# Moving the weight-residual splits and the gate accumulation from the Pool engine to the Vector engine for the merge, GLU, Fourier and output stages

A Trainium2 kernel in raw Bass, reviewed for correctness before it was run.

## The reference

~~~python
import math
import jax, jax.numpy as jnp
from jax import lax
import numpy as np
D_MODEL = 2048
BATCH = 1
SEQ = 512
DEPTH = 1
CTX_LEN = 256
GRID_W = 64
W_CONV = 1024
CONV_K = 3
SSM_H = 16
SSM_P = 64
W_SSM = 1024
SSM_G = W_SSM // SSM_H
W_FFT = 1024
FFT_GROUPS = 4
FFT_GW = W_FFT // FFT_GROUPS
N_BRANCH = 3
RMS_EPS = 1e-6
U_OFF = 4 * W_CONV
IN_WIDTH = 4 * W_CONV + 2 * W_SSM + 2 * W_FFT + N_BRANCH * D_MODEL
kernel_name = "hybrid_conv_s5_fnet_parallel_dit_block"
def _split_proj(p):
    idx = [W_CONV, 2 * W_CONV, 3 * W_CONV, 4 * W_CONV,
           4 * W_CONV + W_SSM, 4 * W_CONV + 2 * W_SSM,
           4 * W_CONV + 2 * W_SSM + W_FFT, 4 * W_CONV + 2 * W_SSM + 2 * W_FFT]
    return jnp.split(p, idx, axis=-1)
def _rmsnorm(x, g):
    x32 = x.astype(jnp.float32)
    y = x32 * lax.rsqrt(jnp.mean(x32 * x32, axis=-1, keepdims=True) + RMS_EPS)
    return (y * g.astype(jnp.float32)).astype(x.dtype)
def _short_conv(v, w):
    ch = v.shape[-1]
    return lax.conv_general_dilated(
        v, w[:, None, :].astype(v.dtype), window_strides=(1,), padding=((1, 1),),
        dimension_numbers=('NWC', 'WIO', 'NWC'), feature_group_count=ch)
def _conv_branch(xa, ba, ca, za, w, on_grid):
    v = ca * xa
    if on_grid:
        bn, t, ch = v.shape
        rows = t // GRID_W
        y = _short_conv(v.reshape(bn * rows, GRID_W, ch), w).reshape(bn, t, ch)
    else:
        y = _short_conv(v, w)
    return ba * y * jax.nn.silu(za)
def _fourier_mix(f):
    bn, t, _ = f.shape
    fg = f.astype(jnp.float32).reshape(bn, t, FFT_GROUPS, FFT_GW)
    y = jnp.fft.fft2(fg, axes=(1, 3), norm='ortho').real
    return y.reshape(bn, t, W_FFT).astype(f.dtype)
def _zoh(lam_re, lam_im, log_dt, b_re, b_im):
    lam_re = lam_re.astype(jnp.float32)
    lam_im = lam_im.astype(jnp.float32)
    b_re = b_re.astype(jnp.float32)
    b_im = b_im.astype(jnp.float32)
    dt = jnp.exp(log_dt.astype(jnp.float32))[:, None]
    mag = jnp.exp(lam_re * dt)
    ang = lam_im * dt
    a_re = mag * jnp.cos(ang)
    a_im = mag * jnp.sin(ang)
    n_re = a_re - 1.0
    n_im = a_im
    den = lam_re * lam_re + lam_im * lam_im
    q_re = (n_re * lam_re + n_im * lam_im) / den
    q_im = (n_im * lam_re - n_re * lam_im) / den
    bb_re = q_re[..., None] * b_re - q_im[..., None] * b_im
    bb_im = q_re[..., None] * b_im + q_im[..., None] * b_re
    return a_re, a_im, bb_re, bb_im
def _combine(e1, e2):
    a1r, a1i, b1r, b1i = e1
    a2r, a2i, b2r, b2i = e2
    return (a2r * a1r - a2i * a1i,
            a2r * a1i + a2i * a1r,
            a2r * b1r - a2i * b1i + b2r,
            a2r * b1i + a2i * b1r + b2i)
def _scan_states(u_g, a_re, a_im, bb_re, bb_im, h0, reverse):
    s_re = jnp.einsum('btgh,gph->btgp', u_g, bb_re)
    s_im = jnp.einsum('btgh,gph->btgp', u_g, bb_im)
    if h0 is not None:
        h_re, h_im = h0
        edge = -1 if reverse else 0
        s_re = s_re.at[:, edge].add(a_re * h_re - a_im * h_im)
        s_im = s_im.at[:, edge].add(a_re * h_im + a_im * h_re)
    t = u_g.shape[1]
    ar = jnp.broadcast_to(a_re, (1, t) + a_re.shape)
    ai = jnp.broadcast_to(a_im, (1, t) + a_im.shape)
    _, _, x_re, x_im = lax.associative_scan(_combine, (ar, ai, s_re, s_im), reverse=reverse, axis=1)
    return x_re, x_im
def _readout(x_re, x_im, c_re, c_im):
    y = (jnp.einsum('btgp,ghp->btgh', x_re, c_re.astype(jnp.float32))
         - jnp.einsum('btgp,ghp->btgh', x_im, c_im.astype(jnp.float32)))
    return y.reshape(y.shape[0], y.shape[1], W_SSM)
def _branches_out(s, parts, y_ssm, on_grid, gate, conv_w, ssm_d, glu_wa, glu_wb,
                  fourier_w, proj_a, proj_b, proj_c, w_out, g_post):
    xa, ba, ca, za, u, zb, f, zc, gl = parts
    ya = _conv_branch(xa, ba, ca, za, conv_w, on_grid) @ proj_a
    y = y_ssm.astype(u.dtype) + ssm_d * u
    y = jax.nn.gelu(y)
    y = (y @ glu_wa) * jax.nn.sigmoid(y @ glu_wb) * jax.nn.silu(zb)
    yb = y @ proj_b
    yc = ((_fourier_mix(f) @ fourier_w) * jax.nn.silu(zc)) @ proj_c
    g = jax.nn.sigmoid(gl).reshape(gl.shape[:-1] + (N_BRANCH, D_MODEL))
    m = g[..., 0, :] * ya + g[..., 1, :] * yb + g[..., 2, :] * yc
    o = m @ w_out
    return s + gate * _rmsnorm(o, g_post)
def setup_inputs(seed: int = 0) -> dict:
    key = jax.random.key(seed)
    ks = jax.random.split(key, 26)
    f32 = jnp.float32
    nrm = lambda k, shape, std: jax.random.normal(k, shape, f32) * std
    inp = {}
    inp['x'] = nrm(ks[0], (BATCH, SEQ, D_MODEL), 1.0)
    inp['c'] = nrm(ks[1], (BATCH, D_MODEL), 1.0)
    inp['ctx'] = nrm(ks[2], (BATCH, CTX_LEN, D_MODEL), 1.0)
    inp['c_ctx'] = nrm(ks[3], (D_MODEL,), 1.0)
    inp['w_ada'] = nrm(ks[4], (DEPTH, D_MODEL, 3 * D_MODEL), 0.5 * D_MODEL ** -0.5)
    inp['b_ada'] = nrm(ks[5], (DEPTH, 3 * D_MODEL), 0.01)
    inp['g_pre'] = 1.0 + nrm(ks[6], (DEPTH, D_MODEL), 0.02)
    inp['g_post'] = 1.0 + nrm(ks[7], (DEPTH, D_MODEL), 0.02)
    inp['w_in'] = nrm(ks[8], (DEPTH, D_MODEL, IN_WIDTH), D_MODEL ** -0.5)
    inp['conv_w'] = nrm(ks[9], (DEPTH, CONV_K, W_CONV), CONV_K ** -0.5)
    inp['ssm_lam_re'] = -0.5 + nrm(ks[10], (DEPTH, 2, SSM_G, SSM_P), 0.01)
    inp['ssm_lam_im'] = (math.pi * jnp.arange(SSM_P, dtype=f32)
                         + nrm(ks[11], (DEPTH, 2, SSM_G, SSM_P), 0.01))
    inp['ssm_log_dt'] = jax.random.uniform(ks[12], (DEPTH, 2, SSM_G), f32,
                                           minval=math.log(1e-3), maxval=math.log(1e-1))
    inp['ssm_b_re'] = nrm(ks[13], (DEPTH, 2, SSM_G, SSM_P, SSM_H), (2 * SSM_H) ** -0.5)
    inp['ssm_b_im'] = nrm(ks[14], (DEPTH, 2, SSM_G, SSM_P, SSM_H), (2 * SSM_H) ** -0.5)
    inp['ssm_c_re'] = nrm(ks[15], (DEPTH, 2, SSM_G, SSM_H, SSM_P), SSM_P ** -0.5)
    inp['ssm_c_im'] = nrm(ks[16], (DEPTH, 2, SSM_G, SSM_H, SSM_P), SSM_P ** -0.5)
    inp['ssm_d'] = nrm(ks[17], (DEPTH, W_SSM), 1.0)
    inp['glu_wa'] = nrm(ks[18], (DEPTH, W_SSM, W_SSM), W_SSM ** -0.5)
    inp['glu_wb'] = nrm(ks[19], (DEPTH, W_SSM, W_SSM), W_SSM ** -0.5)
    inp['fourier_w'] = nrm(ks[20], (DEPTH, W_FFT, W_FFT), W_FFT ** -0.5)
    inp['proj_a'] = nrm(ks[21], (DEPTH, W_CONV, D_MODEL), W_CONV ** -0.5)
    inp['proj_b'] = nrm(ks[22], (DEPTH, W_SSM, D_MODEL), W_SSM ** -0.5)
    inp['proj_c'] = nrm(ks[23], (DEPTH, W_FFT, D_MODEL), W_FFT ** -0.5)
    inp['w_out'] = nrm(ks[24], (DEPTH, D_MODEL, D_MODEL), D_MODEL ** -0.5)
    return inp
def reference(x, c, ctx, c_ctx, w_ada, b_ada, g_pre, g_post, w_in, conv_w,
              ssm_lam_re, ssm_lam_im, ssm_log_dt, ssm_b_re, ssm_b_im, ssm_c_re, ssm_c_im,
              ssm_d, glu_wa, glu_wb, fourier_w, proj_a, proj_b, proj_c, w_out):
    bn, t, _ = x.shape
    lc = ctx.shape[1]
    for l in range(DEPTH):
        last = l == DEPTH - 1
        mod_x = jax.nn.silu(c) @ w_ada[l] + b_ada[l]
        sh_x, sc_x, gt_x = jnp.split(mod_x[:, None, :], 3, axis=-1)
        mod_c = jax.nn.silu(c_ctx) @ w_ada[l] + b_ada[l]
        sh_c, sc_c, gt_c = jnp.split(mod_c, 3)
        h_x = _rmsnorm(x, g_pre[l]) * (1 + sc_x) + sh_x
        h_c = _rmsnorm(ctx, g_pre[l]) * (1 + sc_c) + sh_c
        parts_x = _split_proj(h_x @ w_in[l])
        if last:
            parts_c = None
            u_c = h_c @ w_in[l][:, U_OFF:U_OFF + W_SSM]
        else:
            parts_c = _split_proj(h_c @ w_in[l])
            u_c = parts_c[4]
        u_c_g = u_c.astype(jnp.float32).reshape(bn, lc, SSM_G, SSM_H)
        u_x_g = parts_x[4].astype(jnp.float32).reshape(bn, t, SSM_G, SSM_H)
        ys_x = []
        ys_c = []
        for d in range(2):
            rev = d == 1
            disc = _zoh(ssm_lam_re[l, d], ssm_lam_im[l, d], ssm_log_dt[l, d],
                        ssm_b_re[l, d], ssm_b_im[l, d])
            cr, ci = _scan_states(u_c_g, *disc, None, rev)
            edge = 0 if rev else -1
            h0 = (cr[:, edge], ci[:, edge])
            xr, xi = _scan_states(u_x_g, *disc, h0, rev)
            ys_x.append(_readout(xr, xi, ssm_c_re[l, d], ssm_c_im[l, d]))
            if not last:
                ys_c.append(_readout(cr, ci, ssm_c_re[l, d], ssm_c_im[l, d]))
        new_x = _branches_out(x, parts_x, ys_x[0] + ys_x[1], True, gt_x, conv_w[l], ssm_d[l],
                              glu_wa[l], glu_wb[l], fourier_w[l], proj_a[l], proj_b[l],
                              proj_c[l], w_out[l], g_post[l])
        if not last:
            ctx = _branches_out(ctx, parts_c, ys_c[0] + ys_c[1], False, gt_c, conv_w[l], ssm_d[l],
                                glu_wa[l], glu_wb[l], fourier_w[l], proj_a[l], proj_b[l],
                                proj_c[l], w_out[l], g_post[l])
        x = new_x
    return x
_drawn_inputs = setup_inputs
def setup_inputs(seed=0):
    import zlib
    import numpy as np
    out = dict(_drawn_inputs(seed))
    spreads = {}
    factors = {'ctx': 64.0,
     'c_ctx': 64.0,
     'b_ada': 4.727,
     'g_pre': 5.057,
     'g_post': 67.201,
     'ssm_lam_re': 64.0,
     'ssm_lam_im': 37.824,
     'ssm_log_dt': 44.936,
     'ssm_b_re': 55.168,
     'ssm_b_im': 54.864,
     'ssm_c_re': 54.632,
     'ssm_c_im': 52.896,
     'ssm_d': 4.103,
     'glu_wa': 3.598,
     'glu_wb': 5.848,
     'proj_b': 3.57,
     'fourier_w': 2.997,
     'proj_c': 2.998}
    for name, (base, spread) in spreads.items():
        noise = np.random.default_rng([zlib.crc32(name.encode()), seed]).standard_normal(out[name].shape)
        drawn = base * np.exp(spread * noise) if base else spread * noise
        out[name] = __import__('jax').numpy.asarray(drawn.astype(out[name].dtype))
    for name, factor in factors.items():
        out[name] = (out[name] * factor).astype(out[name].dtype)
    return out
~~~

## The kernel before

This version passed the check below.

Parts that the change does not touch are left out, as marked.

~~~python
import math
import numpy as np
import concourse.bass as bass
from concourse import mybir
F32 = mybir.dt.float32
F32R = mybir.dt.float32r
I32 = mybir.dt.int32
ALU = mybir.AluOpType
ACT = mybir.ActivationFunctionType
D = 2048
T = 512
TC = 256
GRID = 64
W = 1024
H, P, G = 16, 64, 64
FG, FGW = 4, 256
EPS = 1e-6
KD, KW = D // 128, W // 128
TT, CT = T // 128, TC // 128
L = 8
NC, NX = TC // L, T // L
NQ = NC + NX
TU = TC + T
GB = 128 // H
NB = G // GB
PB = GB // 2
COL = dict(xa=0, ba=W, ca=2 * W, za=3 * W, u=4 * W, zb=5 * W, f=6 * W, zc=7 * W, gl=8 * W)
NSLOT = 4
TAB = 2 * (L + 1) * 2 * GB + 2 * 2 * GB * H
GC = 256
UNIT = 8
V_BADA, V_GPRE, V_CONV, V_C, V_CC, V_END = 0, 32, 48, 72, 88, 104
class Count:
    def __init__(self, eng, sem):
        self.eng, self.sem, self.n, self.added = eng, sem, 0, 0
    def add(self, ins):
# ... lines 37 to 39 left out
        return self.n
    def wait(self, n=None):
        self.eng.wait_ge(self.sem, self.n if n is None else n)
    def link(self, ins):
        self.add(ins)
        self.wait()
def repeat(eng, n, body, counts=(), peel=0):
    starts = [c.n for c, _ in counts]
    for i in range(peel):
# ... lines 49 to 58 left out
def program(nc, x, c, ctx, c_ctx, w_ada, b_ada, g_pre, g_post, w_in, conv_w, lam_re, lam_im, log_dt,
# ... lines 60 to 109 left out
    V = r("V", [128, 2, GB, L * H])
    t1 = r("t1", [128, GB * (L + 1) * H * 2])
    Cp = r("Cp", [128, 2, GB, (L + 1) * H])
    VT = r("VT", [128, 2, GB, 128])
    Z = at("Z", [128, 2, 2, PB, NQ], r.p - 2 * GB * 128 * 4)
    M = r("M", [128, GB, 128])
    Tl = r("Tl", [16, GB, 15 * H])
    U = r("U", [128, GB, NQ])
    S = r("S", [128, 2, 2, PB, NQ])
    PH = r("PH", [128, 2, 2, PB, NQ])
    X = r("X", [128, 2, PB, 2, NX])
# ... lines 121 to 153 left out
    ZN = r("ZN", [128, 7, 2, P])
# ... lines 155 to 186 left out
    GG = r("GG", [128, D])
# ... lines 188 to 190 left out
    gate_dram = nc.dram_tensor("gate_dram", (128, D), F32, kind="Internal").ap()
    tab_dram = nc.dram_tensor("tab_dram", (128, NB * TAB), F32, kind="Internal").ap()
    fw_dram = nc.dram_tensor("fw_dram", (W, W), F32, kind="Internal").ap()
    u_dram = nc.dram_tensor("u_dram", (128, NB * TU), F32, kind="Internal").ap()
    y_dram = nc.dram_tensor("y_dram", (128, NB * T), F32, kind="Internal").ap()
    ss = nc.alloc_psum_tensor("ss", [128, 4, 512], F32)
    ac = nc.alloc_psum_tensor("ac", [128, 4, 512], F32)
# ... lines 198 to 236 left out
    ACCS = (4, 4, 8, 12, 8, 4, 8, 8)
# ... lines 238 to 240 left out
    MIX = FG
    def freed(eng, k, i, a):
        eng.wait_ge(ac_free[a % 4], i * (ACCS[k] // 4) + ((A0[k] + a) // 4 + 1
                                                         + (MIX if k >= 6 and a % 4 < 2 else 0)))
    def unit(k, i, j):
        per = len(stream[k][1](0)) if k < 8 else 8
        return i * per + (U0[k] + j), (U0[k] + j) % NSLOT, \
# ... lines 248 to 251 left out
    def _(sp):
# ... lines 253 to 283 left out
        assert not others
        def gate_loads(br, i, j):
            if j == 0 and (br or not isinstance(i, int)):
                col = i * GC + (br * 4 - 1) * GC
                if not isinstance(col, int):
                    sp.compute_val(col * 4)
                sp.wait_ge(gate_used, i * KD + br * 4 * KD)
                sp.dma_start(gate_dram[:, bass.ds(i * GC + (br * 4 - 1) * GC, GC)], gacc[:, :]).then_inc(gate_out, 16)
            if j == 0 and br == 0 and isinstance(i, int):
                sp.wait_ge(a_done, NB)
                y_store(NB - 1)
                sp.wait_ge(y_out, 16 * L * NB)
                sp.wait_ge(y_ps, NB)
                sp.dma_start(yin[:, :], y_dram[:, :]).then_inc(y_in, 16)
            for r in range(4 * j, 4 * j + 4):
                if not isinstance(i, int):
                    sp.compute_val((i * GC + (2 * D + br * 4 * GC)) * 4)
                if br or not isinstance(i, int) or r > 3:
                    sp.wait_ge(gate_used, i * KD + (br * 4 * KD + r - 3))
                sp.dma_start(gwt[:, r % 4, :],
                             w_ada[r * 128:(r + 1) * 128, bass.ds(i * GC + (2 * D + br * 4 * GC), GC)])\
                    .then_inc(gw_in[r % 4], 16)
        def u_store(i, j):
            if not isinstance(i, int):
                sp.compute_val((i * 2 + j) * (TU * 4))
            sp.wait_ge(ac_free[2 * j], i + 1)
            sp.dma_start(u_dram[:, bass.ds((i * 2 + j) * TU, TU)], uS[:, j, :]).then_inc(u_out[j], 16)
        def tab_load(b):
# ... lines 312 to 343 left out
        for k, (turns, units) in enumerate(stream):
            per = len(units(0))
            def body(i):
                if k == 1 and not (isinstance(i, int) and i == 0):
                    tab_load(i)
                for j, (mat, row, col, (ii, m, jj)) in enumerate(units(i)):
# ... lines 350 to 362 left out
                    if k == 1 and j == 1 and isinstance(i, int) and i == 0:
# ... lines 364 to 366 left out
                        for q in range(2):
                            sp.wait_ge(u_out[q], 8 * NB)
                        sp.wait_ge(w_used, U0[1])
                        tab_load(0)
                        u_load(0)
# ... lines 372 to 374 left out
                    if k == 5 and j == 2 and isinstance(i, int):
                        sp.wait_ge(gate_used, D // GC * KD)
                        sp.dma_start(gate_dram[:, D - GC:D], gacc[:, :]).then_inc(gate_out, 16)
                    if k in (2, 4) and j % 3 == 2:
                        gate_loads(k // 2 - 1, i, j // 3)
# ... lines 380 to 386 left out
            if k == 5:
                sp.wait_ge(fw_out, 32 * FG)
                sp.wait_ge(w_used, U0[5])
                sp.dma_start(dftw[:, :, :], dft_w.rearrange("(k p) c -> p k c", p=128)).then_inc(dft_in, 16)
                sp.dma_start(dftt[:, :, :, :], dft_t.rearrange("a (k p) c -> p a k c", p=128)).then_inc(dft_in, 16)
        for cb in range(4):
            for j in range(8):
# ... lines 394 to 398 left out
                if cb == 0 and j == 3:
                    sp.wait_ge(w_used, U0[-1])
                    sp.wait_ge(gate_out, 16 * (D // GC))
                    sp.dma_start(grow[0:1, :], g_post[0:1, :]).then_inc(gp_in, 16)
                    sp.dma_start(baro[0:1, :], b_ada[0:1, 2 * D:3 * D]).then_inc(gp_in, 16)
# ... lines 404 to 413 left out
    def _(pool):
        st = Count(pool, pool_s)
        g = nc.gpsimd
        st.link(g.memset(ident[:, :], 0.0))
        g.affine_select(out=ident[:, :], in_=ident[:, :], compare_op=ALU.not_equal, fill=1.0, base=0,
                        pattern=[[-1, 128]], channel_multiplier=1).then_inc(id_done, 1)
        pool.wait_ge(pw_tab, 6)
        for k in range(KD):
            pool.wait_ge(hh_done, k + 1)
            g.tensor_tensor(hxl[:, k, :], htmp[:, k % 3, 0:T], hxh[:, k, :].bitcast(F32), ALU.subtract)\
                .then_inc(h_done, 1)
        def lo(k, i, j):
            u, s, _ = unit(k, i, j)
            pool.wait_ge(w_hi, u + 1)
            g.tensor_tensor(wlo[:, s, :], wslot[:, s, :], whi[:, (U0[k] + j) % 2, :].bitcast(F32), ALU.subtract)\
                .then_inc(w_lo, 1)
        def conv_turn(b):
            if not (isinstance(b, int) and b == 0):
                pool.wait_ge(x_done, b)
            re, im = (PH[:, ri].rearrange("p d l q -> p (d l) q") for ri in range(2))
            n, lev = 1, 0
            while n < NQ:
                m = min(n, NQ - n)
                pr, pi = (w[:, lev, sl(b, 8)].unsqueeze(2).to_broadcast([128, 8, m]) for w in (PWr, PWi))
                g.tensor_tensor(re[:, :, n:n + m], re[:, :, 0:m], pr, ALU.mult)
                g.tensor_tensor(im[:, :, n:n + m], re[:, :, 0:m], pi, ALU.mult)
                ta = gph[:, 0, :, 0:m]
                tb = gph[:, 1, :, 0:m]
                g.tensor_tensor(ta, im[:, :, 0:m], pi, ALU.mult)
                st.link(g.tensor_tensor(tb, im[:, :, 0:m], pr, ALU.mult))
                g.tensor_tensor(re[:, :, n:n + m], re[:, :, n:n + m], ta, ALU.subtract)
                last = g.tensor_tensor(im[:, :, n:n + m], im[:, :, n:n + m], tb, ALU.add)
                n, lev = n + m, lev + 1
                if n < NQ:
                    st.link(last)
                if lev == 5:
                    lo(1, b, 2)
                if lev == 6:
                    lo(1, b, 3)
            last.then_inc(ph_done, 1)
            for j in range(4, 10):
                lo(1, b, j)
        for j in range(2):
            lo(0, 0, j)
        for i in range(KW // 2):
            for j in range(2, 6):
                lo(0, i, j)
        pool.wait_ge(w_used, U0[1])
        g.memset(PH[:, 0, :, :, 0:1].rearrange("p d l q -> p (d l) q"), 1.0)
        st.link(g.memset(PH[:, 1, :, :, 0:1].rearrange("p d l q -> p (d l) q"), 0.0))
        repeat(pool, NB, conv_turn, [(st, 13)], peel=1)
        def gate_tile(br, i, r):
            n = i * KD + (br * 4 * KD + r)
            pool.wait_ge(gw_in[r % 4], i * 64 + (br * 256 + r // 4 * 16 + 16))
            scale = cs[:, r, 0:1].to_broadcast([128, GC])
            if r == 0:
                if br or not isinstance(i, int):
                    pool.wait_ge(gate_out, i * 16 + br * 64)
                g.tensor_tensor(gacc[:, :], gwt[:, 0, :], scale, ALU.mult).then_inc(gate_used, 1)
            else:
                st.link(g.tensor_tensor(gwt[:, r % 4, :], gwt[:, r % 4, :], scale, ALU.mult))
                pool.wait_ge(gate_used, n)
                g.tensor_tensor(gacc[:, :], gacc[:, :], gwt[:, r % 4, :], ALU.add).then_inc(gate_used, 1)
        def merge_turn(k):
            def body(i):
                for j in range(4):
                    lo(k, i, 3 * j + 2)
                    lo(k, i, 3 * j + 3)
                    for r in (0, 1):
                        gate_tile(k // 2 - 1, i, 4 * j + r)
                    lo(k, i, 3 * j + 4)
                    for r in (2, 3):
                        gate_tile(k // 2 - 1, i, 4 * j + r)
            return body
        pool.wait_ge(y_ps, NB)
        pool.wait_ge(a_done, NB)
        g.memset(ones[:, :], 1.0)
        for k in range(2, 9):
            turns = stream[k][0] if k < 8 else 4
            per = len(stream[k][1](0)) if k < 8 else 8
            if k in (2, 4):
                repeat(pool, turns, merge_turn(k), [(st, KD - 1)], peel=(1 if k == 2 else 0))
            elif k < 8:
                repeat(pool, turns, lambda i: [lo(k, i, j) for j in range(2, per + 2)])
            else:
                repeat(pool, turns - 1, lambda i: [lo(k, i, j) for j in range(2, per + 2)])
                for j in range(2, per):
                    lo(k, turns - 1, j)
    @blk.tensor
    def _(pe):
        mm, tr = nc.tensor.matmul, nc.tensor.transpose
        pe.wait_ge(id_done, 1)
        pe.wait_ge(vec_in, 96)
        tr(ss[:, 0, 0:V_END], vrow[:, :], ident[0:V_END, 0:V_END])
        tr(ss[:, 1, 0:G], drow[:, :, :].rearrange("n l h -> n (l h)"), ident[0:G, 0:G]).then_inc(vec_ps, 1)
        pe.wait_ge(cs_done, 1)
        def ada_half(h):
            for q in range(4 * h, 4 * h + 4):
                if q >= 4:
                    pe.wait_ge(row_cp, q - 3)
                for k in range(4):
                    n = 4 * q + k
                    pe.wait_ge(ada_in[n % 4], 16 * (n // 4 + 1))
                    for j in range(4):
                        last = mm(ac[0:2, q % 4, :], cs[:, 4 * k + j, :], ring[:, n % 4, j, :],
                                  start=(k == 0 and j == 0), stop=(k == 3 and j == 3))
                    last.then_inc(ada_used, 1)
        def cols_half(h):
            pe.wait_ge(row_cp, 4 * h + 4)
            for k in range(KD):
                n = h * KD + k
                last = tr(ss[:, 0, 2 * n:2 * n + 2], rows[:, n * 128:(n + 1) * 128], ident[0:2, 0:2])
            last.then_inc(col_ps, 1)
        ada_half(0)
        pe.wait_ge(zn_done, 1)
        for n in range(7):
            last = tr(ss[:, n // 4, (n % 4) * 128:(n % 4 + 1) * 128],
                      ZN[:, n].rearrange("q a p -> q (a p)"), ident[:, :])
        last.then_inc(p0_ps, 1)
        pe.wait_ge(b_in, 64)
        pe.wait_ge(p0_cp, 1)
        for h in range(H):
            last = tr(ss[:, h // 4, (h % 4) * 128:(h % 4 + 1) * 128],
                      braw[:, :, :].rearrange("q r (p h) -> q (r p) h", h=H)[:, :, h], ident[:, :])
# ... lines 538 to 561 left out
        def product(k, i, j, nu, a, rhs):
            bank = a % 4
            mix = MIX if k >= 6 and bank < 2 else 0
            if A0[k] + a >= 4 or not isinstance(i, int) or i:
                pe.wait_ge(ac_free[bank], i * (ACCS[k] // 4) + ((A0[k] + a) // 4 + mix))
            for v in range(nu):
                u, s, arrived = unit(k, i, j + v)
                h = (U0[k] + j + v) % 2
                pe.wait_ge(w_hi, u + 1)
                for q in range(UNIT):
                    w = whi[:, h, q * 128:(q + 1) * 128]
                    xh, xl = rhs(v * UNIT + q)
                    mm(ac[:, bank, :], w, xh, start=(v == 0 and q == 0), stop=False)
                    mm(ac[:, bank, :], w, xl, start=False, stop=False)
                pe.wait_ge(w_lo, u + 1)
                for q in range(UNIT):
                    last = mm(ac[:, bank, :], wlo[:, s, q * 128:(q + 1) * 128], rhs(v * UNIT + q)[0],
                              start=False, stop=(v == nu - 1 and q == UNIT - 1))
                last.then_inc(w_used, 1)
        def u_turn(i):
            for j in range(2):
                for a in (2 * j, 2 * j + 1):
                    n = i * 4 + a
                    if a >= 4 or not isinstance(n, int) or n >= 4:
                        pe.wait_ge(ac_free[a], i)
                for v in range(2):
                    u, s, _ = unit(0, i, 2 * j + v)
                    pe.wait_ge(w_hi, u + 1)
                    for q in range(UNIT):
                        n = v * UNIT + q
# ... lines 592 to 599 left out
                        mm(ac[:, 2 * j + 1, 0:TC], w, hcl[:, n, :], start=False, stop=False)
                    pe.wait_ge(w_lo, u + 1)
                    for q in range(UNIT):
                        n = v * UNIT + q
# ... lines 604 to 647 left out
        def merge(k, ready):
            def body(i):
                for j in range(4):
                    product(k, i, 3 * j, 2, 2 * j, xs_of)
# ... lines 652 to 664 left out
        merge(4, (ba_done, KW))
        def f_turn(i):
            for j in range(4):
                product(5, i, 2 * j, 2, j, xs_of)
# ... lines 669 to 683 left out
        for gr in range(FG):
# ... lines 685 to 691 left out
            for a in range(2):
                pe.wait_ge(ac_free[a], A0[6] // 4 + gr)
                for t in range(TT):
                    last = mm(ac[:, a, :], pp[:, gr % 2, t, a * 128:(a + 1) * 128], dftt[:, a, t, :],
# ... lines 696 to 705 left out
        for cb in range(4):
# ... lines 707 to 709 left out
            for j in range(8):
                u, s, _ = unit(8, cb, j)
                pe.wait_ge(w_hi, u + 1)
                pe.wait_ge(w_lo, u + 1)
                if cb == 0:
                    pe.wait_ge(ml_done, 2 * j + 2)
                for t in range(TT):
                    if j == 0 and cb == 0:
                        pe.wait_ge(ac_free[t], A0[8] // 4 + (MIX if t < 2 else 0))
                    if j == 0 and cb > 1:
                        pe.wait_ge(o_free, 4 * (cb - 2) + t + 1)
                    for q in range(2):
                        kk = 2 * j + q
# ... lines 723 to 742 left out
    def _(act):
# ... lines 744 to 779 left out
        def hi(k, i, j):
# ... lines 781 to 783 left out
            act.wait_ge(w_in_s[s], arrived)
            cp(whi[:, (U0[k] + j) % 2, :], wslot[:, s, :]).then_inc(w_hi, 1)
        for k in range(KD):
            act.wait_ge(ht_done, k + 1)
# ... lines 788 to 792 left out
        def u_turn(i):
            for j in range(2):
# ... lines 795 to 800 left out
                o = uS[:, j, :].rearrange("p (l c) -> p l c", c=NQ)
                cp(o[:, :, 0:NC], places(ac[:, 2 * j + 1, 0:TC])).then_inc(ac_free[2 * j + 1], 1)
                act.wait_ge(ac_free[2 * j + 1], i + 1)
                cp(o[:, :, NC:NQ], places(ac[:, 2 * j, :])).then_inc(ac_free[2 * j], 1)
        repeat(act, KW // 2, u_turn, peel=1)
        def conv_turn(b):
# ... lines 807 to 817 left out
            hi(1, b, 3)
            act.wait_ge(w_used, b * 8 + (U0[1] + 2))
            cp(xas[:, :], ac[:, 0, :]).then_inc(ac_free[0], 1)
            if not first:
                act.wait_ge(x_done, b)
# ... lines 823 to 861 left out
            hi(1, b, 9)
            act.wait_ge(w_used, b * 8 + (U0[1] + 8))
            if not first:
                act.wait_ge(a_done, b)
# ... lines 866 to 874 left out
        def merge(k):
            def body(i):
                for j in range(4):
                    hi(k, i, 3 * j + 2)
                    hi(k, i, 3 * j + 3)
                    act.wait_ge(w_used, i * 12 + (U0[k] + 3 * j + 2))
                    if j:
                        freed(act, k, i, 2 * j - 1)
                    elif not isinstance(i, int) or i:
                        freed(act, k, i - 1, 7)
                    a(gsig[:, :], ac[:, (2 * j) % 4, :], ACT.Sigmoid).then_inc(ac_free[(2 * j) % 4], 1)
                    hi(k, i, 3 * j + 4)
                    if k == 2 and j % 2:
                        act.wait_ge(ge_in, i * 2 + (j + 1) // 2)
                        a(gtm1[:, :], gtm1[:, :], ACT.Tanh, scale=math.sqrt(2.0 / math.pi)).then_inc(ge_th, 1)
            repeat(act, KD // 4, body, peel=1)
        merge(2)
        def glu_turn(i):
            for j in range(4):
                hi(3, i, 4 * j + 2)
                hi(3, i, 4 * j + 3)
                act.wait_ge(w_used, i * 16 + (U0[3] + 4 * j + 2))
                if j or not isinstance(i, int) or i:
                    act.wait_ge(gl_done, i * 4 + j)
                a(gsig[:, :], ac[:, (3 * j) % 4, :], ACT.Sigmoid).then_inc(gl_sig, 1)
                hi(3, i, 4 * j + 4)
                hi(3, i, 4 * j + 5)
                act.wait_ge(w_used, i * 16 + (U0[3] + 4 * j + 4))
                a(gtm1[:, :], ac[:, (3 * j + 2) % 4, :], ACT.Sigmoid).then_inc(ac_free[(3 * j + 2) % 4], 1)
        freed(act, 2, 3, 7)
        act.wait_ge(b2_done, KW)
        repeat(act, KW // 4, glu_turn, peel=1)
        act.wait_ge(gl_done, 8)
        merge(4)
        def f_turn(i):
            for j in range(4):
                hi(5, i, 2 * j + 2)
                hi(5, i, 2 * j + 3)
                act.wait_ge(w_used, i * 8 + (U0[5] + 2 * j + 2))
                cp(fT[:, bass.ds(i * (4 * T) + j * T, T)], ac[:, j, :]).then_inc(ac_free[j], 1)
        repeat(act, KW // 4, f_turn)
        act.wait_ge(gate_out, 16 * (D // GC))
        act.wait_ge(zeroed, 1)
        freed(act, 4, 3, 7)
        for gr in range(FG + 1):
# ... lines 920 to 927 left out
            if gr:
                act.wait_ge(pw_done, 2 * gr - 1)
                act.wait_ge(ac_free[1], A0[6] // 4 + gr - 1)
                cp(gsig[:, :], ac[:, 0, :]).then_inc(ac_free[0], 1)
        def fw_turn(i):
            for j in range(4):
                hi(6, i, 3 * j + 2)
                hi(6, i, 3 * j + 3)
                act.wait_ge(w_used, i * 12 + (U0[6] + 3 * j + 2))
                if j:
                    freed(act, 6, i, 2 * j - 2)
                elif not isinstance(i, int) or i:
                    freed(act, 6, i - 1, 6)
                a(gsig[:, :], ac[:, (2 * j) % 4, :], ACT.Sigmoid).then_inc(zc_sig, 1)
                hi(6, i, 3 * j + 4)
        act.wait_ge(ac_free[1], A0[6] // 4 + MIX)
        repeat(act, KW // 4, fw_turn, peel=1)
        freed(act, 6, 1, 6)
        merge(7)
        for cb in range(4):
# ... lines 948 to 952 left out
            for t in range(TT):
                if t < 3:
                    act.wait_ge(ac_done, 3 * cb + t + 1)
                else:
                    act.wait_ge(w_used, U0[-1] + 8 * cb + 8)
                if cb or t:
                    act.wait_ge(sq_done, 4 * cb + t)
                a(gtm2[:, :], (ac, ss)[cb % 2][:, t, :], ACT.Square, accum_out=ssq[:, 4 * t + cb:4 * t + cb + 1])\
                    .then_inc(sq_done, 1)
# ... lines 962 to 964 left out
    def _(dve):
# ... lines 966 to 977 left out
        MAGIC = 1.5 * 2.0 ** 23
        def nearest(o, i, scale):
            link(ts_(o, i, scale, MAGIC, ALU.mult, ALU.add))
            link(ts_(o, o, MAGIC, None, ALU.subtract))
# ... lines 982 to 1080 left out
        for n in range(6):
# ... lines 1082 to 1085 left out
            tt(PWr[:, n + 1, :], PWr[:, n + 1, :], a0, ALU.subtract)
            ts_(PWi[:, n + 1, :], a1, 2.0, None, ALU.mult).then_inc(pw_tab, 1)
            dve.wait_ge(pw_tab, n + 1)
        dve.wait_ge(brw_done, 1)
# ... lines 1090 to 1093 left out
        dve.wait_ge(act_s, 6)
        ts_(small[:, 40:46], small[:, 32:38], 1.0 / D, EPS, ALU.mult, ALU.add).then_inc(var_done, 1)
        dve.wait_ge(var_done, 1)
        def rsqrt(n, rt):
# ... lines 1098 to 1114 left out
        def context_lo(k):
            dve.wait_ge(hh_done, k + 1)
            tt(hcl[:, k, :], htmp[:, k % 3, T:TU], hch[:, k, :].bitcast(F32), ALU.subtract).then_inc(hc_done, 1)
        for k in range(KD):
            dve.wait_ge(h_ps, k + 1)
# ... lines 1120 to 1141 left out
        def conv_turn(b):
# ... lines 1143 to 1167 left out
            dve.wait_ge(cp_done, b + 1)
            dve.wait_ge(w_used, b * 8 + (U0[1] + 4))
            freed(dve, 1, b, 0)
            tt(cv[:, :], ac[:, 1, :], xas[:, :], ALU.mult).then_inc(ac_free[1], 1)
            freed(dve, 1, b, 1)
            dve.wait_ge(u_in, b * (16 * L) + 16 * L)
# ... lines 1174 to 1205 left out
            P_, S_ = (lambda ri: g3(PH[:, ri])[:, :, w]), (lambda ri: g3(S[:, ri])[:, :, w])
# ... lines 1207 to 1213 left out
            for ri in range(2):
                op = ALU.subtract if ri == 0 else ALU.add
                for s in range(2):
                    for d in range(2):
                        oa, ob = (t1[64 * s:64 * s + 64, (2 * ri + k) * 512 + d * 256:(2 * ri + k) * 512 + d * 256 + 256]
                                  .rearrange("p (l c) -> p l c", l=PB) for k in range(2))
                        dst = X[64 * ri:64 * ri + 64, d, :, s, :]
                        last = tt(dst if d == 0 else dst[:, :, ::-1], oa, ob, op)
            last.then_inc(x_done, 1)
            dve.wait_ge(t_cp, b + 1)
            for q in range(2):
                o = Tl[:, 4 * q:4 * q + 4, 112:128]
                last = tt(o, o, ss[0:H, q, :].rearrange("p (g c) -> p g c", g=4)[:, :, 0:H], ALU.add)
            last.then_inc(t_add, 1)
            dve.wait_ge(w_used, b * 8 + (U0[1] + 8))
            dve.wait_ge(sig_done, b + 1)
            tt(cy[:, :], cy[:, :], ac[:, 2, :], ALU.mult).then_inc(ac_free[2], 1)
            tt(sg[:, :], sg[:, :], ac[:, 3, :], ALU.mult).then_inc(ac_free[3], 1)
            freed(dve, 1, b, 2)
            freed(dve, 1, b, 3)
            tt(Abr[:, sl(b, T)], cy[:, :], sg[:, :], ALU.mult).then_inc(a_done, 1)
            dve.wait_ge(y_ps, b + 1)
            dve.wait_ge(us_done, b + 1)
            yo = ys[:, :, :].rearrange("p g c -> p (g c)")
            tt(yo, yo, ss[:, 0, :], ALU.add).then_inc(y_pre, 1)
        st.add(cpy(vcv[:, :].rearrange("p (b k) -> p k b", k=3),
                   vecs[:, V_CONV:V_CONV + 24].rearrange("p (k b) -> p k b", k=3)))
        st.wait()
        dve.wait_ge(w_used, U0[1])
        dve.wait_ge(tab_out, 16 * TAB_STORES)
        for j in range(2):
            dve.wait_ge(u_out[j], 8 * NB)
        repeat(dve, NB, conv_turn, [(st, CONV_STEPS)], peel=1)
        dve.wait_ge(a_done, NB)
        dve.wait_ge(y_pre, NB)
        dve.wait_ge(y_ps, NB)
        dve.wait_ge(m_in, 128 * NB)
        dve.wait_ge(y_out, 16 * L * NB)
        for n in range(KW):
            src = Abr[:, sl(n, T)]
            dve.wait_ge(hit_done, n + 1)
            tt(bal[:, n, :], src, hit[:, n % 4, :].bitcast(F32), ALU.subtract).then_inc(hl_done, 1)
            cpy(bah[:, n, :], src).then_inc(hs_done, 1)
        dve.wait_ge(y_in, 16)
        def split(hi, lo, src=gt[:, :]):
            link(cpy(hi, src))
            return tt(lo, src, hi.bitcast(F32), ALU.subtract)
        by_place = lambda q: q.rearrange("p (c l) -> p l c", l=L)
        def gelu_in(b):
            y = yin[:, bass.ds(b * T, T)].rearrange("p (l c) -> p l c", c=NX)
            o = by_place(gtm1[:, :])
            link(tt(o, y, y, ALU.mult))
            link(ts_(gtm1[:, :], gtm1[:, :], 0.044715, 1.0, ALU.mult, ALU.add))
            tt(o, o, y, ALU.mult).then_inc(ge_in, 1)
        def gelu_out(b):
            y = yin[:, bass.ds(b * T, T)].rearrange("p (l c) -> p l c", c=NX)
            dve.wait_ge(ge_th, b + 1)
            link(stt(by_place(gt[:, :]), by_place(gtm1[:, :]), 1.0, y, ALU.add, ALU.mult))
            link(ts_(gt[:, :], gt[:, :], 0.5, None, ALU.mult))
            o = b2nd[:, bass.ds(b, 1), :, :].rearrange("p a h t -> p (a h) t")
            split(o[:, 0, :], o[:, 1, :]).then_inc(b2_done, 1)
        def merge(k, br):
            def body(i):
                for j in range(4):
                    o = mT[:, bass.ds(i * (4 * T) + j * T, T)]
                    freed(dve, k, i, 2 * j)
                    dve.wait_ge(w_used, i * 12 + (U0[k] + 3 * j + 3))
                    free = ac_free[(2 * j + 1) % 4]
                    if br and (j or not isinstance(i, int) or i):
                        dve.wait_ge(m_done, i * 4 + (16 * (br - 1) + j))
                    tt(o if br == 0 else gtm2[:, :], ac[:, (2 * j + 1) % 4, :], gsig[:, :], ALU.mult)\
                        .then_inc(free, 1)
                    if br == 0 and j % 2:
                        gelu_in(i * 2 + j // 2)
                        gelu_out(i * 2 + j // 2)
                    if br:
                        freed(dve, k, i, 2 * j + 1)
                        tt(o if br == 1 else gt[:, :], o, gtm2[:, :], ALU.add).then_inc(m_done, 1)
                    if br == 2:
                        dve.wait_ge(m_done, i * 4 + (16 + j + 1))
                        n = bass.ds(i * 4 + j, 1)
                        split(mhi[:, n, :].rearrange("p a t -> p (a t)"),
                              mlo[:, n, :].rearrange("p a t -> p (a t)")).then_inc(ml_done, 1)
            repeat(dve, KD // 4, body, [(st, (10, 0, 4)[br])], peel=(1 if br == 1 else 0))
        merge(2, 0)
        freed(dve, 2, 3, 5)
        freed(dve, 2, 3, 7)
        def glu_turn(i):
            for j in range(4):
                za, wa, wb = ((3 * j + q) % 4 for q in range(3))
                dve.wait_ge(gl_sig, i * 4 + (j + 1))
                dve.wait_ge(w_used, i * 16 + (U0[3] + 4 * j + 4))
                tt(gtm2[:, :], ac[:, za, :], gsig[:, :], ALU.mult).then_inc(ac_free[za], 1)
                freed(dve, 3, i, 3 * j + 2)
                tt(gtm1[:, :], ac[:, wa, :], gtm1[:, :], ALU.mult).then_inc(ac_free[wa], 1)
                freed(dve, 3, i, 3 * j)
                freed(dve, 3, i, 3 * j + 1)
                tt(gt[:, :], gtm1[:, :], gtm2[:, :], ALU.mult).then_inc(gl_done, 1)
                dve.wait_ge(gl_done, i * 4 + (j + 1))
                n = bass.ds(i * 4 + j, 1)
                split(bah[:, n, :].rearrange("p a t -> p (a t)"),
                      bal[:, n, :].rearrange("p a t -> p (a t)")).then_inc(ba_done, 1)
        repeat(dve, KW // 4, glu_turn, [(st, 4)])
        merge(4, 1)
        v.memset(p128[:, :, :], 0.0)
        dve.wait_ge(dft_in, 32)
        dve.wait_ge(gate_out, 16 * (D // GC))
        v.memset(pp[:, :, :, 128:129].rearrange("p a t c -> p (a t) c"), 0.0).then_inc(zeroed, 1)
        for gr in range(FG):
            dve.wait_ge(ac_free[0], A0[6] // 4 + gr + 1)
            dve.wait_ge(pw_done, 2 * gr + 2)
            link(tt(gt[:, :], ac[:, 1, :], gsig[:, :], ALU.add))
            tt(gtm2[:, :], gsig[:, :], ac[:, 1, :], ALU.subtract).then_inc(ac_free[1], 1)
            split(b2nd[:, 2 * gr, 0, :], b2nd[:, 2 * gr, 1, :])
            dve.wait_ge(ac_free[1], A0[6] // 4 + gr + 1)
            link(split(b2nd[:, 2 * gr + 1, 0, :], b2nd[:, 2 * gr + 1, 1, :], gtm2[:, :]))
        dve.wait_ge(y128_ps, 1)
        for gr in range(FG):
            link(cpy(gt[0:1, :], ss[32 * gr:32 * gr + 1, 0, :]))
            last = split(b2nd[0:1, 2 * gr + 1, 0, :], b2nd[0:1, 2 * gr + 1, 1, :], gt[0:1, :])
            if gr < FG - 1:
                link(last)
        last.then_inc(mix_done, 1)
        def fw_turn(i):
            for j in range(4):
                zc, fw = (2 * j) % 4, (2 * j + 1) % 4
                dve.wait_ge(zc_sig, i * 4 + (j + 1))
                tt(gtm2[:, :], ac[:, zc, :], gsig[:, :], ALU.mult).then_inc(ac_free[zc], 1)
                freed(dve, 6, i, 2 * j)
                dve.wait_ge(w_used, i * 12 + (U0[6] + 3 * j + 3))
                tt(gt[:, :], ac[:, fw, :], gtm2[:, :], ALU.mult).then_inc(ac_free[fw], 1)
                freed(dve, 6, i, 2 * j + 1)
                n = bass.ds(i * 4 + j, 1)
                split(bah[:, n, :].rearrange("p a t -> p (a t)"),
                      bal[:, n, :].rearrange("p a t -> p (a t)")).then_inc(ba_done, 1)
        repeat(dve, KW // 4, fw_turn, [(st, 4)])
        merge(7, 2)
        flat = ss[:, :, :].rearrange("p q c -> p (q c)")
        dve.wait_ge(gb_ps, 1)
        cpy(GG[:, :], flat).then_inc(gg_done, 1)
        dve.wait_ge(gg_done, 1)
        dve.wait_ge(gpr_ps, 1)
        tt(GG[:, :], GG[:, :], flat, ALU.mult).then_inc(gg_done, 1)
        dve.wait_ge(gg_done, 2)
        for cb in range(4):
            for t in range(TT):
                dve.wait_ge(sq_done, 4 * cb + t + 1)
                w = slice(cb * 512, cb * 512 + 512)
                tt(Og[:, t, w], (ac, ss)[cb % 2][:, t, :], GG[:, w], ALU.mult).then_inc(o_free, 1)
        link(v.tensor_reduce(small[:, 40:44], ssq[:, :].rearrange("p (t c) -> p t c", t=TT),
                             mybir.AxisListType.X, ALU.add))
        ts_(small[:, 40:44], small[:, 40:44], 1.0 / D, EPS, ALU.mult, ALU.add).then_inc(var_done, 1)
        dve.wait_ge(var_done, 2)
        link(rsqrt(4, 2))
        dve.wait_ge(o_free, 4 * TT)
        dve.wait_ge(xr_in, 64)
        for t in range(TT):
            for h in range(2):
                o = Og[:, t, h * D // 2:(h + 1) * D // 2]
                stt(o, o, small[:, 52 + t:53 + t], xr[:, t, h * D // 2:(h + 1) * D // 2], ALU.mult, ALU.add)\
                    .then_inc(o_done, 1)
    block.__exit__(None, None, None)
EXTRAS = (5, 6, 8, 9, 11, 13, 15, 17, 19, 21)
CONV_STEPS = 9
TAB_STORES = 2 * (L + 1) + 2
NAMES = ['x', 'c', 'ctx', 'c_ctx', 'w_ada', 'b_ada', 'g_pre', 'g_post', 'w_in', 'conv_w', 'ssm_lam_re',
         'ssm_lam_im', 'ssm_log_dt', 'ssm_b_re', 'ssm_b_im', 'ssm_c_re', 'ssm_c_im', 'ssm_d', 'glu_wa', 'glu_wb',
         'fourier_w', 'proj_a', 'proj_b', 'proj_c', 'w_out']
def fourier_tables():
    k = np.arange(FGW)
    w = 2 * np.pi * (np.outer(k, k) % FGW) / FGW
    dft_w = np.concatenate([np.cos(w)[:, 0:FGW // 2 + 1], np.sin(w)[:, 1:FGW // 2]], 1) / np.sqrt(FGW)
    k = np.arange(T)
    w = 2 * np.pi * (np.outer(k, k) % T) / T
    dft_t = np.stack([np.cos(w), -np.sin(w)]) / np.sqrt(T)
    return dft_w.astype(np.float32), dft_t.astype(np.float32)
def kernel(**inputs):
    import concourse.bacc as bacc
    from concourse.bass_utils import run_bass_kernel_spmd
    nc = bacc.Bacc("TRN2", target_bir_lowering=False, num_devices=1)
    dft_w, dft_t = fourier_tables()
    arrays, args = {}, []
# ... lines 1396 to 1398 left out
    for name, a in arrays.items():
        args.append(nc.dram_tensor(name, a.shape, mybir.dt.from_np(a.dtype), kind="ExternalInput").ap())
    args.append(nc.dram_tensor("out", (1, T, D), F32, kind="ExternalOutput").ap())
    program(nc, *args)
    r = run_bass_kernel_spmd(nc, [arrays], core_ids=[0])
    return r.results[0]["out"]
~~~

## The change

From stage 2 on, the change takes the low-part subtraction of each weight unit (`lo`) and the adaLN gate accumulation (`gate_tile`) off Pool and interleaves them with the Vector engine's existing work. The gate step becomes one fused multiply-add per tile instead of an in-place multiply plus an add. The `lo` calls sit about two units ahead of TensorE, so the `w_hi` / `w_lo` / `w_used` pipeline keeps its shape. The `y_in` wait moves into `gelu_in`, so the first splits need not wait for the load of `yin`.

~~~diff
--- before.py
+++ after.py
@@ -461,45 +461,11 @@
         pool.wait_ge(w_used, U0[1])
         g.memset(PH[:, 0, :, :, 0:1].rearrange("p d l q -> p (d l) q"), 1.0)
         st.link(g.memset(PH[:, 1, :, :, 0:1].rearrange("p d l q -> p (d l) q"), 0.0))
         repeat(pool, NB, conv_turn, [(st, 13)], peel=1)
-        def gate_tile(br, i, r):
-            n = i * KD + (br * 4 * KD + r)
-            pool.wait_ge(gw_in[r % 4], i * 64 + (br * 256 + r // 4 * 16 + 16))
-            scale = cs[:, r, 0:1].to_broadcast([128, GC])
-            if r == 0:
-                if br or not isinstance(i, int):
-                    pool.wait_ge(gate_out, i * 16 + br * 64)
-                g.tensor_tensor(gacc[:, :], gwt[:, 0, :], scale, ALU.mult).then_inc(gate_used, 1)
-            else:
-                st.link(g.tensor_tensor(gwt[:, r % 4, :], gwt[:, r % 4, :], scale, ALU.mult))
-                pool.wait_ge(gate_used, n)
-                g.tensor_tensor(gacc[:, :], gacc[:, :], gwt[:, r % 4, :], ALU.add).then_inc(gate_used, 1)
-        def merge_turn(k):
-            def body(i):
-                for j in range(4):
-                    lo(k, i, 3 * j + 2)
-                    lo(k, i, 3 * j + 3)
-                    for r in (0, 1):
-                        gate_tile(k // 2 - 1, i, 4 * j + r)
-                    lo(k, i, 3 * j + 4)
-                    for r in (2, 3):
-                        gate_tile(k // 2 - 1, i, 4 * j + r)
-            return body
         pool.wait_ge(y_ps, NB)
         pool.wait_ge(a_done, NB)
         g.memset(ones[:, :], 1.0)
-        for k in range(2, 9):
-            turns = stream[k][0] if k < 8 else 4
-            per = len(stream[k][1](0)) if k < 8 else 8
-            if k in (2, 4):
-                repeat(pool, turns, merge_turn(k), [(st, KD - 1)], peel=(1 if k == 2 else 0))
-            elif k < 8:
-                repeat(pool, turns, lambda i: [lo(k, i, j) for j in range(2, per + 2)])
-            else:
-                repeat(pool, turns - 1, lambda i: [lo(k, i, j) for j in range(2, per + 2)])
-                for j in range(2, per):
-                    lo(k, turns - 1, j)
     @blk.tensor
     def _(pe):
         mm, tr = nc.tensor.matmul, nc.tensor.transpose
         pe.wait_ge(id_done, 1)
@@ -1253,14 +1219,30 @@
             src = Abr[:, sl(n, T)]
             dve.wait_ge(hit_done, n + 1)
             tt(bal[:, n, :], src, hit[:, n % 4, :].bitcast(F32), ALU.subtract).then_inc(hl_done, 1)
             cpy(bah[:, n, :], src).then_inc(hs_done, 1)
-        dve.wait_ge(y_in, 16)
+        def lo(k, i, j):
+            u, s, _ = unit(k, i, j)
+            dve.wait_ge(w_hi, u + 1)
+            tt(wlo[:, s, :], wslot[:, s, :], whi[:, (U0[k] + j) % 2, :].bitcast(F32), ALU.subtract)\
+                .then_inc(w_lo, 1)
+        def gate_tile(br, i, r):
+            n = i * KD + (br * 4 * KD + r)
+            dve.wait_ge(gw_in[r % 4], i * 64 + (br * 256 + r // 4 * 16 + 16))
+            if r == 0:
+                if br or not isinstance(i, int):
+                    dve.wait_ge(gate_out, i * 16 + br * 64)
+                ts_(gacc[:, :], gwt[:, 0, :], cs[:, 0, 0:1], None, ALU.mult).then_inc(gate_used, 1)
+            else:
+                dve.wait_ge(gate_used, n)
+                stt(gacc[:, :], gwt[:, r % 4, :], cs[:, r, 0:1], gacc[:, :], ALU.mult, ALU.add)\
+                    .then_inc(gate_used, 1)
         def split(hi, lo, src=gt[:, :]):
             link(cpy(hi, src))
             return tt(lo, src, hi.bitcast(F32), ALU.subtract)
         by_place = lambda q: q.rearrange("p (c l) -> p l c", l=L)
         def gelu_in(b):
+            dve.wait_ge(y_in, 16)
             y = yin[:, bass.ds(b * T, T)].rearrange("p (l c) -> p l c", c=NX)
             o = by_place(gtm1[:, :])
             link(tt(o, y, y, ALU.mult))
             link(ts_(gtm1[:, :], gtm1[:, :], 0.044715, 1.0, ALU.mult, ALU.add))
@@ -1275,15 +1257,24 @@
         def merge(k, br):
             def body(i):
                 for j in range(4):
                     o = mT[:, bass.ds(i * (4 * T) + j * T, T)]
+                    lo(k, i, 3 * j + 2)
+                    if br < 2:
+                        for r in (0, 1):
+                            gate_tile(br, i, 4 * j + r)
+                    lo(k, i, 3 * j + 3)
+                    if br < 2:
+                        for r in (2, 3):
+                            gate_tile(br, i, 4 * j + r)
                     freed(dve, k, i, 2 * j)
                     dve.wait_ge(w_used, i * 12 + (U0[k] + 3 * j + 3))
                     free = ac_free[(2 * j + 1) % 4]
                     if br and (j or not isinstance(i, int) or i):
                         dve.wait_ge(m_done, i * 4 + (16 * (br - 1) + j))
                     tt(o if br == 0 else gtm2[:, :], ac[:, (2 * j + 1) % 4, :], gsig[:, :], ALU.mult)\
                         .then_inc(free, 1)
+                    lo(k, i, 3 * j + 4)
                     if br == 0 and j % 2:
                         gelu_in(i * 2 + j // 2)
                         gelu_out(i * 2 + j // 2)
                     if br:
@@ -1293,18 +1284,22 @@
                         dve.wait_ge(m_done, i * 4 + (16 + j + 1))
                         n = bass.ds(i * 4 + j, 1)
                         split(mhi[:, n, :].rearrange("p a t -> p (a t)"),
                               mlo[:, n, :].rearrange("p a t -> p (a t)")).then_inc(ml_done, 1)
-            repeat(dve, KD // 4, body, [(st, (10, 0, 4)[br])], peel=(1 if br == 1 else 0))
+            repeat(dve, KD // 4, body, [(st, (10, 0, 4)[br])], peel=(1 if br < 2 else 0))
         merge(2, 0)
         freed(dve, 2, 3, 5)
         freed(dve, 2, 3, 7)
         def glu_turn(i):
             for j in range(4):
                 za, wa, wb = ((3 * j + q) % 4 for q in range(3))
+                lo(3, i, 4 * j + 2)
+                lo(3, i, 4 * j + 3)
                 dve.wait_ge(gl_sig, i * 4 + (j + 1))
+                tt(gtm2[:, :], ac[:, za, :], gsig[:, :], ALU.mult).then_inc(ac_free[za], 1)
+                lo(3, i, 4 * j + 4)
+                lo(3, i, 4 * j + 5)
                 dve.wait_ge(w_used, i * 16 + (U0[3] + 4 * j + 4))
-                tt(gtm2[:, :], ac[:, za, :], gsig[:, :], ALU.mult).then_inc(ac_free[za], 1)
                 freed(dve, 3, i, 3 * j + 2)
                 tt(gtm1[:, :], ac[:, wa, :], gtm1[:, :], ALU.mult).then_inc(ac_free[wa], 1)
                 freed(dve, 3, i, 3 * j)
                 freed(dve, 3, i, 3 * j + 1)
@@ -1314,8 +1309,12 @@
                 split(bah[:, n, :].rearrange("p a t -> p (a t)"),
                       bal[:, n, :].rearrange("p a t -> p (a t)")).then_inc(ba_done, 1)
         repeat(dve, KW // 4, glu_turn, [(st, 4)])
         merge(4, 1)
+        def f_turn(i):
+            for j in range(2, 10):
+                lo(5, i, j)
+        repeat(dve, KW // 4, f_turn)
         v.memset(p128[:, :, :], 0.0)
         dve.wait_ge(dft_in, 32)
         dve.wait_ge(gate_out, 16 * (D // GC))
         v.memset(pp[:, :, :, 128:129].rearrange("p a t c -> p (a t) c"), 0.0).then_inc(zeroed, 1)
@@ -1336,27 +1335,35 @@
         last.then_inc(mix_done, 1)
         def fw_turn(i):
             for j in range(4):
                 zc, fw = (2 * j) % 4, (2 * j + 1) % 4
+                lo(6, i, 3 * j + 2)
+                lo(6, i, 3 * j + 3)
                 dve.wait_ge(zc_sig, i * 4 + (j + 1))
                 tt(gtm2[:, :], ac[:, zc, :], gsig[:, :], ALU.mult).then_inc(ac_free[zc], 1)
                 freed(dve, 6, i, 2 * j)
                 dve.wait_ge(w_used, i * 12 + (U0[6] + 3 * j + 3))
                 tt(gt[:, :], ac[:, fw, :], gtm2[:, :], ALU.mult).then_inc(ac_free[fw], 1)
+                lo(6, i, 3 * j + 4)
                 freed(dve, 6, i, 2 * j + 1)
                 n = bass.ds(i * 4 + j, 1)
                 split(bah[:, n, :].rearrange("p a t -> p (a t)"),
                       bal[:, n, :].rearrange("p a t -> p (a t)")).then_inc(ba_done, 1)
         repeat(dve, KW // 4, fw_turn, [(st, 4)])
         merge(7, 2)
         flat = ss[:, :, :].rearrange("p q c -> p (q c)")
+        for j in range(2, 8):
+            lo(8, 0, j)
         dve.wait_ge(gb_ps, 1)
         cpy(GG[:, :], flat).then_inc(gg_done, 1)
         dve.wait_ge(gg_done, 1)
+        lo(8, 0, 8)
         dve.wait_ge(gpr_ps, 1)
         tt(GG[:, :], GG[:, :], flat, ALU.mult).then_inc(gg_done, 1)
         dve.wait_ge(gg_done, 2)
         for cb in range(4):
+            for j in range(2 if cb else 9, 10 if cb < 3 else 8):
+                lo(8, cb, j)
             for t in range(TT):
                 dve.wait_ge(sq_done, 4 * cb + t + 1)
                 w = slice(cb * 512, cb * 512 + 512)
                 tt(Og[:, t, w], (ac, ss)[cb % 2][:, t, :], GG[:, w], ALU.mult).then_inc(o_free, 1)
~~~

## The check

The check is the build for the chip, then a run in the instruction-level simulator with its race detector on. The run must end, and the outputs must be finite and agree with the reference within bounds. The ways it can end:

A. it passes
B. a data race: two accesses to the same memory (SBUF, PSUM or DRAM) that nothing orders, a PSUM bank conflict among them
C. a semaphore race: a wait that different increments can meet, or an increment or clear that is not ordered with a wait and can change what the wait sees
D. deadlock or hang: instructions wait on each other for ever, whether the build finds the cycle, the simulator stops, or the run times out
E. NaN or inf turns up in an output or on the way
F. wrong values: finite, but they differ from the reference by more than the check allows
G. a read of memory that was never written or still holds another tile's data, or an access out of bounds
H. the build refuses the kernel: no space, an operand or instruction that the hardware rules do not allow, or a check of the builder such as low-precision accumulation
I. the chip stops the program with an error

## The review, before the run

**Unit numbers.** Stage 0 has 4×4 = 16 units and stage 1 has 8×8 = 64, so `U0[2]` = 80. Pool's last `conv_turn(7)` runs `lo(1, 7, 9)`, which is unit 81 and the 82nd increment of `w_lo`. DVE starts with `lo(2, 0, 2)`, which is unit 82 and the 83rd.

**Coverage.** The merges call `3j+2..3j+4`, giving 2..13. GLU gives 2..17, `f_turn` 2..9 and `fw_turn` 2..13. Stage 8 gets 6+1+1+8+8+6 = 30, plus two from `merge(7)`, which makes 32. No unit is missing or doubled.

**Deadlock.**
- Merge: `lo(3j+2)` needs `hi(3j+2)`, which needs unit 3j, whose low part came in the previous trip. `lo(3j+4)` needs unit 3j+2, whose low part came earlier in the same trip.
- GLU: `lo(4j+4)` and `lo(4j+5)` need units 4j+2 and 4j+3, split at the top of the trip. Their banks were freed in trip j-1.
- Gate: the SP load of tile r needs `gate_used` at r-3, met in the previous j. `gate_out` reaches 64 before branch 1's first tile.
- Tail: `lo(8,0,7)` precedes `gb_ps`, unit 8 comes between the two `gg_done` steps and unit 9 after both. This is consistent with the visible waits.

**Counts.** `gate_tile` and `lo` use no `link`, so the `st` steps stay 10, 0, 4 and 4. `gw_in` gains 64 per turn and 256 per branch, as waited.

**Buffers.** The `gacc` chain is held by `gate_used`, and `gwt` reuse by the same count. `wlo[s]` was last read by unit u-4. That read is covered because `hi(u)` must follow use of unit u-2 to reuse its `whi` half. The `mT` write before `y_in` still follows DVE's `y_ps`, `m_in` and `y_out` waits. The operand forms of `ts_` and `stt` match existing uses.

**Least trusted: the handover of `w_lo`.** The semaphore now has two producers. DVE's unit 82 waits only `w_hi >= 83`. ACT's `hi(82)` needs `w_used >= 81` to reuse the `whi` half, which means PE finished unit 80 and hence saw `w_lo >= 81`. Nothing in that chain contains Pool's unit 81.

DVE's earlier waits (`a_done`, `y_pre`, `y_ps`, `m_in`, `y_out`, `hit_done`) come from DVE, PE, SP or ACT work that does not depend on `lo(1, 7, 9)`. Pool's `ph_done` is raised before `lo` 4..9.

PE's `pe.wait_ge(w_lo, u + 1)` for unit 81 asks for 82. That can be met by Pool's increment for unit 81, or by 81 plus DVE's increment for unit 82. In the second case PE would read `wlo[:, 1, :]` before Pool wrote it. In practice Pool is early, but no wait makes it so. DVE needs a wait on `w_lo >= U0[2] + 2` before its first `lo`.

**Second fault: `ones`.** Pool's `g.memset(ones[:, :], 1.0)` carries no increment. Previously the Pool `lo` calls after it raised `w_lo`, and PE's waits on those ordered the fill before any use. Now Pool raises no semaphore after the memset. A read of `ones` by another engine is therefore unordered. The reader is not shown, but the likely one is PE's gate broadcast behind `gb_ps`. That read comes near the end of the run, long after unit 81, so the `w_lo` ambiguity should be reported first. If the detector tolerates the two producers, the `ones` race stops the run instead.

**Numerics.** The fused gate step keeps the same order of sums, so no visible error is expected.

Chances: A 4, B 38, C 50, D 4, E 1, F 1, G 1, H 1, I 0.

Forecast: C

## The result

The version failed with a semaphore race.

~~~text
SemaphoreRace: DVE (I-8704) increments semaphore 178:w_lo from 82 to 83 and is not ordered after PE (I-3447)'s wait for it >= 82, which can be met by Pool (I-1941) (incremented it to 82) and also by this update: on hardware the wait may pass after either.
~~~

## The repair

A later version passed the same check. Against the failing version:

~~~diff
--- before.py
+++ after.py
@@ -456,21 +456,18 @@
         for j in range(2):
             lo(0, 0, j)
         for i in range(KW // 2):
             for j in range(2, 6):
                 lo(0, i, j)
         pool.wait_ge(w_used, U0[1])
         g.memset(PH[:, 0, :, :, 0:1].rearrange("p d l q -> p (d l) q"), 1.0)
         st.link(g.memset(PH[:, 1, :, :, 0:1].rearrange("p d l q -> p (d l) q"), 0.0))
         repeat(pool, NB, conv_turn, [(st, 13)], peel=1)
-        pool.wait_ge(y_ps, NB)
-        pool.wait_ge(a_done, NB)
-        g.memset(ones[:, :], 1.0)
     @blk.tensor
     def _(pe):
         mm, tr = nc.tensor.matmul, nc.tensor.transpose
         pe.wait_ge(id_done, 1)
         pe.wait_ge(vec_in, 96)
         tr(ss[:, 0, 0:V_END], vrow[:, :], ident[0:V_END, 0:V_END])
         tr(ss[:, 1, 0:G], drow[:, :, :].rearrange("n l h -> n (l h)"), ident[0:G, 0:G]).then_inc(vec_ps, 1)
         pe.wait_ge(cs_done, 1)
         def ada_half(h):
@@ -1280,18 +1277,19 @@
                     if br:
                         freed(dve, k, i, 2 * j + 1)
                         tt(o if br == 1 else gt[:, :], o, gtm2[:, :], ALU.add).then_inc(m_done, 1)
                     if br == 2:
                         dve.wait_ge(m_done, i * 4 + (16 + j + 1))
                         n = bass.ds(i * 4 + j, 1)
                         split(mhi[:, n, :].rearrange("p a t -> p (a t)"),
                               mlo[:, n, :].rearrange("p a t -> p (a t)")).then_inc(ml_done, 1)
             repeat(dve, KD // 4, body, [(st, (10, 0, 4)[br])], peel=(1 if br < 2 else 0))
+        dve.wait_ge(w_lo, U0[2] + 2)
         merge(2, 0)
         freed(dve, 2, 3, 5)
         freed(dve, 2, 3, 7)
         def glu_turn(i):
             for j in range(4):
                 za, wa, wb = ((3 * j + q) % 4 for q in range(3))
                 lo(3, i, 4 * j + 2)
                 lo(3, i, 4 * j + 3)
                 dve.wait_ge(gl_sig, i * 4 + (j + 1))
@@ -1309,18 +1307,19 @@
                 split(bah[:, n, :].rearrange("p a t -> p (a t)"),
                       bal[:, n, :].rearrange("p a t -> p (a t)")).then_inc(ba_done, 1)
         repeat(dve, KW // 4, glu_turn, [(st, 4)])
         merge(4, 1)
         def f_turn(i):
             for j in range(2, 10):
                 lo(5, i, j)
         repeat(dve, KW // 4, f_turn)
         v.memset(p128[:, :, :], 0.0)
+        v.memset(ones[:, :], 1.0)
         dve.wait_ge(dft_in, 32)
         dve.wait_ge(gate_out, 16 * (D // GC))
         v.memset(pp[:, :, :, 128:129].rearrange("p a t c -> p (a t) c"), 0.0).then_inc(zeroed, 1)
         for gr in range(FG):
             dve.wait_ge(ac_free[0], A0[6] // 4 + gr + 1)
             dve.wait_ge(pw_done, 2 * gr + 2)
             link(tt(gt[:, :], ac[:, 1, :], gsig[:, :], ALU.add))
             tt(gtm2[:, :], gsig[:, :], ac[:, 1, :], ALU.subtract).then_inc(ac_free[1], 1)
             split(b2nd[:, 2 * gr, 0, :], b2nd[:, 2 * gr, 1, :])
~~~

## Which parts matter

Each of these was run through the same check:

- only the part of the repair at lines 465 to 467 (from `pool.wait_ge(y_ps, NB)`) of the failing version: failed with a semaphore race, as before
- only the part of the repair at lines 1289 to 1289 (from `merge(2, 0)`) of the failing version: failed with a data race ("RaceCondition: Single-core race (core 0) / READ(ones_135) without proper synchronization with prior op WRITE(ones_135) which is Pool instruction #444, but this READ is only synchronized with Pool instructions through #443. / Prior Instruction I-1946 :  PL Memset wait:S[a_done]>=8 out=[dt.float32@ones_135_set:[[128, 128], [1, 128]]] mode=Const constant=1065353216 ")
- only the part of the repair at lines 1318 to 1318 (from `dve.wait_ge(dft_in, 32)`) of the failing version: failed with a semaphore race, as before
- the repair without its part at lines 465 to 467 (from `pool.wait_ge(y_ps, NB)`) of the failing version: failed with a data race ("RaceCondition: Single-core race (core 0) / WRITE(ones_135) without proper synchronization with prior op WRITE(ones_135) which is Pool instruction #444, but this WRITE is only synchronized with Pool instructions through #443. / Prior Instruction I-1946 :  PL Memset wait:S[a_done]>=8 out=[dt.float32@ones_135_set:[[128, 128], [1, 128]]] mode=Const constant=1065353216 ")
- the repair without its part at lines 1289 to 1289 (from `merge(2, 0)`) of the failing version: failed with a semaphore race, as before
- the repair without its part at lines 1318 to 1318 (from `dve.wait_ge(dft_in, 32)`) of the failing version: read memory that it had not written, or went out of bounds ("RuntimeError: Attempt to read data for sbuf tensor ones_135 (id: 92) accessed memory that's potentially conflicting with /   - B1_93 (line 70, ")

## Why

**The fault.** The change gives `w_lo` a second producer without a handover. Pool still splits the stage 1 units and ends in the last `conv_turn` with `lo(1, b, j)` at b = 7, j = 9. DVE now starts at `lo(k, i, 3 * j + 2)` in `merge(2, 0)`.

Stage 0 has 4 turns of 4 units and stage 1 has 8 turns of 8, so `U0[1]` is 16 and `U0[2]` is 80. Pool's last unit is 16 + 56 + 9 = 81, which raises `w_lo` from 81 to 82. DVE's first unit is 80 + 2 = 82, which raises it to 83 if Pool has finished. These are the numbers in the message.

PE waits `pe.wait_ge(w_lo, u + 1)`, so for unit 81 it asks for 82. Two histories reach that count. In one, Pool has done unit 81. In the other, Pool stands at 81, DVE does unit 82 first, and the count becomes 82 while `wlo[:, 1, :]` (81 mod 4 = 1) does not yet hold unit 81.

DVE's new `lo` waits only `dve.wait_ge(w_hi, u + 1)`, here 83. That is ACT's progress. `whi` has two halves, so ACT presumably writes unit 82's half only after PE has used unit 80; the gating line inside `hi` is left out. Finishing unit 80 implies `w_lo` >= 81, which covers Pool's unit 80 but not its unit 81. The visible DVE waits before the merge do not cover it either: `a_done` and `y_pre` are raised by DVE, and nothing shown makes the others depend on Pool's last `lo`. The checker agrees that no order exists.

Before the change every increment of `w_lo` came from Pool in program order, so a count named one unit. With waits that take each count to name one unit, a shared count needs one producer, or an order between the increments of two.

**The repair.** `dve.wait_ge(w_lo, U0[2] + 2)` before `merge(2, 0)` makes DVE wait for 82 before its first increment. At that moment only Pool has incremented, so 82 again means that unit 81 is written, and DVE's first update makes 83. This is a cure, since the bad history is no longer possible. The part runs decide it: the repair without this line fails with the semaphore race as before, and each of the other two parts alone leaves that race.

**The second fault behind it.** With only that wait added, the run fails with a data race on `ones`. Pool's `g.memset(ones[:, :], 1.0)` is now Pool's last instruction (#444) and carries no increment. The reader is synchronised only through #443. Earlier, the Pool `lo` calls after the memset raised `w_lo`, which could carry that order; the change removed them.

The other two parts of the repair belong together and cure this one. The Pool memset and its waits go, and `v.memset(ones[:, :], 1.0)` appears on DVE, ahead of later DVE increments such as `zeroed`. Leaving the Pool memset in gives a write–write race on `ones`. Leaving the DVE memset out gives a read of memory nobody wrote as `ones`. Neither part bears on the reported semaphore race.

**Not settled.** The line that reads `ones` is not printed, so the exact semaphore that orders it after the DVE memset is not shown. An increment on the Pool memset with a matching wait at the reader might also do (not run).

## On a chip

Yes, it could do harm: PE could multiply with the old contents of slot 1 of `wlo` and accumulate a wrong residual with no error raised, though Pool would have to lag behind a good deal of DVE work. This rests on the code, on the tool's words "on hardware the wait may pass after either", and on the Trainium skill's architecture overview, which states that engines run in parallel and synchronise only through semaphores; no chip run is shown.

## The review in hindsight

The review named the cause and chose the right letter. The deciding step was to number units across the stage boundary and then ask what DVE's first `lo` really waits for: "Nothing in that chain contains Pool's unit 81." From there it got both histories of the count 82, and its proposed wait, `w_lo >= U0[2] + 2`, is the line that the repair adds.

It also found the unordered `ones` fill and said it would come second, which the run with only the `w_lo` wait confirms.

Two statements went beyond the evidence. "In practice Pool is early" is an estimate with no timing behind it. The guess that the reader of `ones` is "PE's gate broadcast behind `gb_ps`" stays unconfirmed, since the message does not name the reader. Neither affected the forecast. The 38 given to a data race was high for a fault that the review itself ranked second.

## What to carry to other kernels

When work that increments a counting semaphore moves from one engine to another part-way through a kernel, find the last count of the old producer and the first of the new one. Make the new producer wait for the old one's final count before its first increment, unless something else already orders the two; without an order a consumer's threshold can be met by the wrong increment. Also look at what the moved instructions were silently ordering: an instruction with no increment of its own, such as a memset, can lose its ordering when the increments after it on that engine go away. Fixing the first reported race may only uncover the next, as it did here.
